# A change to a kernel

A Trainium2 kernel in Tile for eight cores. Each change is traced through the code before it is run; then its result is given, and at the end why.

## The inputs

From the reference program:

~~~python
D_MODEL = 1024
BATCH = 1
SEQ = 512
DEPTH = 2
CHUNK = 64
N_MIXERS = 2
EPS = 1e-6
SSD_EXPAND = 2
SSD_D_INNER = SSD_EXPAND * D_MODEL
SSD_HEAD_DIM = 64
SSD_N_HEADS = SSD_D_INNER // SSD_HEAD_DIM
SSD_N_GROUPS = 8
SSD_HEADS_PER_GROUP = SSD_N_HEADS // SSD_N_GROUPS
SSD_D_STATE = 128
SSD_CONV_W = 4
SSD_BC_DIM = SSD_N_GROUPS * SSD_D_STATE
SSD_CONV_DIM = SSD_D_INNER + 2 * SSD_BC_DIM
SSD_IN_DIM = SSD_D_INNER + SSD_CONV_DIM + SSD_N_HEADS
SC_WIDTH = D_MODEL
SC_CONV_W = 3
FFN_HIDDEN = 2816
FFN_CONV_W = 3
N_SSD_LAYERS = (DEPTH + 1) // 2
N_SC_LAYERS = DEPTH // 2
kernel_name = "hybrid_ssd_shortconv_convffn_sandwich"
_drawn_inputs = setup_float32
def setup_float32(seed: int = 0) -> dict:
    key = jax.random.key(0)
    ks = jax.random.split(key, 20)
    f32 = jnp.float32
    nrm = lambda k, shape, s: jax.random.normal(k, shape, f32) * s
    x = jax.random.normal(ks[0], (BATCH, SEQ, D_MODEL), f32)
    gains = lambda k: 1.0 + nrm(k, (DEPTH, D_MODEL), 0.02)
    dt0 = jnp.exp(jax.random.uniform(ks[8], (N_SSD_LAYERS, SSD_N_HEADS), f32,
                                     np.float32(np.log(1e-3)), np.float32(np.log(1e-1))))
    return {
        "x": x,
        "mix_pre_g": gains(ks[1]),
        "mix_post_g": gains(ks[2]),
        "ffn_pre_g": gains(ks[3]),
        "ffn_post_g": gains(ks[4]),
        "ssd_w_in": nrm(ks[5], (N_SSD_LAYERS, D_MODEL, SSD_IN_DIM), D_MODEL ** -0.5),
        "ssd_conv_w": nrm(ks[6], (N_SSD_LAYERS, SSD_CONV_W, SSD_CONV_DIM), SSD_CONV_W ** -0.5),
        "ssd_conv_b": nrm(ks[7], (N_SSD_LAYERS, SSD_CONV_DIM), 0.01),
        "ssd_dt_bias": dt0 + jnp.log(-jnp.expm1(-dt0)),
        "ssd_A_log": jnp.log(jax.random.uniform(ks[9], (N_SSD_LAYERS, SSD_N_HEADS), f32, 1.0, 16.0)),
        "ssd_D": 1.0 + nrm(ks[10], (N_SSD_LAYERS, SSD_N_HEADS), 0.1),
        "ssd_norm_w": 1.0 + nrm(ks[11], (N_SSD_LAYERS, SSD_D_INNER), 0.02),
        "ssd_w_out": nrm(ks[12], (N_SSD_LAYERS, SSD_D_INNER, D_MODEL), SSD_D_INNER ** -0.5),
        "sc_w_in": nrm(ks[13], (N_SC_LAYERS, D_MODEL, 3 * SC_WIDTH), D_MODEL ** -0.5),
        "sc_conv_w": nrm(ks[14], (N_SC_LAYERS, SC_CONV_W, SC_WIDTH), SC_CONV_W ** -0.5),
        "sc_w_out": nrm(ks[15], (N_SC_LAYERS, SC_WIDTH, D_MODEL), SC_WIDTH ** -0.5),
        "ffn_w_up": nrm(ks[16], (DEPTH, D_MODEL, 2 * FFN_HIDDEN), D_MODEL ** -0.5),
        "ffn_conv_w": nrm(ks[17], (DEPTH, FFN_CONV_W, FFN_HIDDEN), FFN_CONV_W ** -0.5),
        "ffn_conv_b": nrm(ks[18], (DEPTH, FFN_HIDDEN), 0.01),
        "ffn_w_down": nrm(ks[19], (DEPTH, FFN_HIDDEN, D_MODEL), FFN_HIDDEN ** -0.5),
    }
def setup_float32(seed=0):
    import zlib
    import numpy as np
    out = dict(_drawn_inputs(seed))
    spreads = {}
    factors = {'ffn_post_g': 3.155, 'ssd_conv_b': 3.454, 'ffn_conv_b': 6.286}
    for name, (base, spread) in spreads.items():
        noise = np.random.default_rng([zlib.crc32(name.encode()), seed]).standard_normal(out[name].shape)
        drawn = base * np.exp(spread * noise) if base else spread * noise
        out[name] = __import__('jax').numpy.asarray(drawn.astype(out[name].dtype))
    for name, factor in factors.items():
        out[name] = (out[name] * factor).astype(out[name].dtype)
    return out
def setup_inputs():
    return {k: jnp.asarray(v).astype(jnp.bfloat16) for k, v in setup_float32(0).items()}
~~~

## The kernel

This version passes the check below.

~~~python
import concourse.bass as bass
from concourse import mybir
from concourse.masks import make_identity
A = mybir.AluOpType
F = mybir.ActivationFunctionType
BF = mybir.dt.bfloat16
F32 = mybir.dt.float32
ALL = ("core_a", "core_b", "hbm")
RG = [list(range(8))]
EPS = 1e-6
NJ = 4
T = 128
D = 1024
def input_shard_spec():
    return {
        "ssd_w_out": (None, ALL, None),
        "ffn_w_down": (None, ALL, None),
        "sc_w_out": (None, ALL, None),
        "ssd_norm_w": (None, ALL),
        "sc_conv_w": (None, None, ALL),
        "ffn_conv_w": (None, None, ALL),
        "ffn_conv_b": (None, ALL),
        "ssd_dt_bias": (None, ALL),
        "ssd_A_log": (None, ALL),
        "ssd_D": (None, ALL),
    }
def kernel(tc, ins, outs):
    from contextlib import ExitStack
    with ExitStack() as ctx:
        _Kernel(tc, ins, outs, ctx).build()
class _Kernel:
    def __init__(self, tc, ins, outs, ctx):
        self.tc, self.nc, self.ins, self.out = tc, tc.nc, ins, outs[0]
        self.ctx = ctx
        pool = lambda name, bufs, **k: ctx.enter_context(tc.tile_pool(name=name, bufs=bufs, **k))
        self.const = pool("const", 1)
        self.work = pool("work", 2)
        self.small = pool("small", 2)
        self.ps = pool("ps", 2, space=bass.MemoryType.PSUM)
        self.ps1 = pool("ps1", 1, space=bass.MemoryType.PSUM)
    def c(self, name, shape, dt=BF):
        return self.const.tile(shape, dt, name=name)
    def w(self, tag, shape, dt=BF):
        return self.work.tile(shape, dt, name=tag, tag=tag)
    def s(self, tag, shape, dt=F32):
        return self.small.tile(shape, dt, name=tag, tag=tag)
    def p(self, tag, shape, dt=F32):
        return (self.ps if tag in ("u2", "dn") else self.ps1).tile(shape, dt, name="ps_" + tag, tag=tag)
    def constants(self):
        nc = self.nc
        self.ident = self.c("ident", [128, 128])
        make_identity(nc, self.ident[:])
        self.ident4 = self.c("ident4", [4, 4], F32)
        nc.vector.tensor_copy(self.ident4[:], self.ident[0:4, 0:4])
        self.tri = self.c("tri", [128, 128])
        nc.gpsimd.memset(self.tri[:], 1.0)
        nc.gpsimd.affine_select(out=self.tri[:], in_=self.tri[:], compare_op=A.is_ge, fill=0.0, base=0,
                                pattern=[[1, 128]], channel_multiplier=-1)
        self.ones = self.c("ones", [128, 128])
        nc.gpsimd.memset(self.ones[:], 1.0)
        self.epst = self.c("epst", [128, 1], F32)
        nc.vector.memset(self.epst[:], EPS)
        self.sel = self.c("sel", [128, 16])
        with nc.allow_low_precision("0/1 selection matrix, exact"):
            nc.vector.tensor_reduce(out=self.sel[:], in_=self.ident[:].rearrange("p (s t) -> p t s", s=8),
                                    axis=mybir.AxisListType.X, op=A.add)
        self.eps2 = self.c("eps2", [128, 1], F32)
        nc.vector.memset(self.eps2[:], EPS * EPS)
        self.sele = self.c("sele", [128, 16])
        nc.vector.tensor_scalar(self.sele[:], self.sel[:], EPS * D / 2048, None, A.mult)
        self.selc = self.c("selc", [32, 16])
        nc.vector.tensor_tensor(self.selc[:], self.ident[0:32, 0:16], self.ident[0:32, 16:32], A.add)
    def loads(self):
        nc, ins = self.nc, self.ins
        pid = nc.sync.partition_id()
        def ld(out, in_):
            return nc.sync.dma_start(out=out, in_=in_)
        later = self.later = []
        cw, cb = ins["ssd_conv_w"], ins["ssd_conv_b"]
        x = ins["x"]
        self.xo = self.c("xo", [64, D])
        xs = x[0].rearrange("(j t) d -> j t d", j=NJ)[:, bass.ds(pid * 16, 16), :]
        ld(self.xo[:], xs)
        self.pr0 = self.c("pr0", [2, D])
        ld(self.pr0[:], ins["mix_pre_g"][:, :])
        wi = ins["ssd_w_in"][0].rearrange("(k p) c -> p k c", p=128)
        self.wx = self.c("wx", [128, 8, 256])
        self.wb = self.c("wb", [128, 8, 128])
        self.wc = self.c("wc", [128, 8, 128])
        self.wz = self.c("wz", [128, 8, 256])
        self.wdt = self.c("wdt", [128, 8, 32])
        ld(self.wdt[:], wi[:, :, 6144:6176])
        ld(self.wx[:], wi[:, :, bass.ds(pid * 256 + 2048, 256)])
        self.hp = self.c("hp", [128, 3, 4])
        self.prow = self.c("prow", [32, D])
        prow = self.prow
        nc.vector.memset(prow[:], 0.0)
        self.brow = self.c("brow", [128, 512])
        nc.vector.memset(self.brow[:], 0.0)
        ld(self.hp[:, 0, :], ins["ssd_dt_bias"][0:1, :].to_broadcast([128, 4]))
        ld(self.hp[:, 1, :], ins["ssd_A_log"][0:1, :].to_broadcast([128, 4]))
        ld(self.wb[:], wi[:, :, bass.ds(pid * 128 + 4096, 128)])
        ld(self.brow[0:1, 0:256], cb[:, bass.ds(pid * 256, 256)])
        ld(self.brow[0:1, 256:384], cb[:, bass.ds(pid * 128 + 2048, 128)])
        ld(self.brow[0:1, 384:512], cb[:, bass.ds(pid * 128 + 3072, 128)])
        ld(self.wc[:, 0:4, :], wi[:, 0:4, bass.ds(pid * 128 + 5120, 128)])
        ld(self.hp[:, 2, :], ins["ssd_D"][0:1, :].to_broadcast([128, 4]))
        pa = nc.gpsimd.partition_id()
        la = lambda out, in_: nc.gpsimd.dma_start(out=out, in_=in_)
        la(prow[8:12, 0:256], cw[0, :, bass.ds(pa * 256, 256)])
        la(prow[8:12, 256:384], cw[0, :, bass.ds(pa * 128 + 2048, 128)])
        la(prow[8:12, 384:512], cw[0, :, bass.ds(pa * 128 + 3072, 128)])
        def add(out, in_):
            later.append(lambda: ld(out, in_))
        add(self.wc[:, 4:8, :], wi[:, 4:8, bass.ds(pid * 128 + 5120, 128)])
        for k in (0, 4):
            add(self.wz[:, k:k + 4, :], wi[:, k:k + 4, bass.ds(pid * 256, 256)])
        add(prow[13:14, 0:256], ins["ssd_norm_w"][0:1, :])
        for i, n in enumerate(("mix_pre_g", "mix_post_g", "ffn_pre_g", "ffn_post_g")):
            add(prow[2 * i:2 * i + 2, :], ins[n][:, :])
        add(prow[14:17, 0:128], ins["sc_conv_w"][0, :, :])
        add(prow[17:23, 0:352], ins["ffn_conv_w"][:, :, :].rearrange("l t i -> (l t) i"))
        add(prow[23:25, 0:352], ins["ffn_conv_b"][:, :])
        self.wo = self.c("wo", [128, 2, D])
        for b in range(2):
            add(self.wo[:, b, :], ins["ssd_w_out"][0, b * 128:b * 128 + 128, :])
        self.wg, self.wv, self.wd = [], [], []
        self.wsc = self.c("wsc", [128, 8, 3, 128])
        self.wso = self.c("wso", [128, D])
        for l in range(2):
            up = ins["ffn_w_up"][l].rearrange("(k p) c -> p k c", p=128)
            dn = ins["ffn_w_down"][l]
            g = self.c(f"wg{l}", [128, 8, 384])
            v = self.c(f"wv{l}", [128, 8, 384])
            d = self.c(f"wd{l}", [128, 3, D])
            nc.gpsimd.memset(g[:, :, 352:384], 0.0)
            nc.gpsimd.memset(v[:, :, 352:384], 0.0)
            for t, o in ((g, 0), (v, 2816)):
                for k in range(0, 8, 2):
                    add(t[:, k:k + 2, 0:352], up[:, k:k + 2, bass.ds(pid * 352 + o, 352)])
            for b, n in enumerate((128, 128, 96)):
                add(d[0:n, b, :], dn[b * 128:b * 128 + n, :])
            self.wg.append(g)
            self.wv.append(v)
            self.wd.append(d)
            if l == 0:
                ws = ins["sc_w_in"][0].rearrange("(k p) c -> p k c", p=128)
                for i in range(3):
                    for k in (0, 4):
                        add(self.wsc[:, k:k + 4, i, :], ws[:, k:k + 4, bass.ds(pid * 128 + i * 1024, 128)])
                add(self.wso[:], ins["sc_w_out"][0])
    def fetch(self, n, after=True):
        for _ in range(n):
            if self.later:
                i = self.later.pop(0)()
                if after:
                    self.tc.add_manual_dep(
                        i.ins, self.mark.ins.name,
                        mybir.DependencyInfo(mybir.DependencyClass.Sync, mybir.DependencyReason.DATA),
                        reason="pace the weight loads")
    def own_tokens(self):
        with self.tc.high_priority(offset=5000):
            px = self.first_norm()
        self.res = []
        for j in range(NJ):
            q = self.c(f"res{j}", [128, 8, 16], F32)
            self.nc.vector.tensor_copy(q[:], px[:, :, 16 * j:16 * j + 16])
            self.res.append(q)
    def first_norm(self):
        nc = self.nc
        px = self.p("u1", [128, 8, 64], BF)
        for k in range(8):
            nc.tensor.transpose(px[:, k, :], self.xo[:, k * 128:(k + 1) * 128], self.ident[0:64, 0:64])
        pg = self.p("u2", [128, 8, 2], BF)
        for k in range(8):
            nc.tensor.transpose(pg[:, k, :], self.pr0[:, k * 128:(k + 1) * 128], self.ident[0:2, 0:2])
        sq = self.w("sgs", [128, 8, 64])
        nc.scalar.activation(sq[:], px[:], F.Square)
        ss = self.p("ch", [128, 64])[:]
        for k in range(8):
            nc.tensor.matmul(ss, self.ones[:], sq[:, k, :], start=k == 0, stop=k == 7)
        self.warm(4)
        g0 = self.c("g0", [128, 8], F32)
        nc.vector.tensor_copy(g0[:], pg[:, :, 0])
        xg = self.w("sgl", [128, 8, 64], F32)
        nc.vector.tensor_tensor(xg[:], px[:], g0[:].unsqueeze(2).to_broadcast([128, 8, 64]), A.mult)
        r = self.rstd(ss, D, [128, 64], "r0")
        obs = []
        for j in range(NJ):
            ob = self.s(f"ob0{j}", [128, 8, 16], BF)
            t = slice(16 * j, 16 * j + 16)
            i = nc.vector.tensor_tensor(ob[:], xg[:, :, t], r[:, t].unsqueeze(1).to_broadcast([128, 8, 16]), A.mult)
            obs.append(ob)
            if j < 2:
                self.gather(0, j, ob)
            if j == 1:
                self.mark = self.mark0 = i
                self.fetch(1)
        pdt = self.p("sm", [16, 4, 32])
        for j in range(NJ):
            for k in range(8):
                self.mark = nc.tensor.matmul(pdt[:, j, :], obs[j][:, k, :], self.wdt[:, k, :], start=k == 0, stop=k == 7)
        dsnd = self.c("dsnd", [16, 4, 32], F32)
        nc.scalar.copy(dsnd[:], pdt[:])
        cc, sem = self.cc, self.cc.sems[40]
        inc = cc.remote_dma_broadcast_einops(self.dtr[:], dsnd[:], remote_sem=sem,
                                             rearrange="R t j (S h) -> S (R t) j h", sizes={"S": 8, "R": 8})
        cc.wait_inc(sem, inc, acquire=[self.dtr[:]])
        for j in range(2, NJ):
            self.gather(0, j, obs[j])
        return px
    def warm(self, n, tag="cv"):
        scr = self.p(tag, [128, 512])
        for _ in range(n):
            self.nc.tensor.matmul(scr[:].rearrange("p (h l) -> p h l", h=4), self.ident[:],
                                  self.tri[:].unsqueeze(1).to_broadcast([128, 4, 128]), start=True, stop=True)
    def conv_params(self):
        nc = self.nc
        pt = self.p("u2", [128, 4, 32], BF)
        for k in range(4):
            nc.tensor.transpose(pt[:, k, :], self.prow[:, k * 128:(k + 1) * 128], self.ident[0:32, 0:32])
        self.cwt = self.c("cwt", [128, 4, 4], F32)
        nc.vector.tensor_copy(self.cwt[:], pt[:, :, 8:12])
        self.dg = self.c("dg", [128, 16, 128])
        for b in range(4):
            for t in range(4):
                if b == 3:
                    nc.scalar.activation(self.dg[:, 4 * b + t, :], self.ident[:], F.Copy, scale=self.cwt[:, b, t:t + 1])
                else:
                    nc.vector.tensor_scalar(self.dg[:, 4 * b + t, :], self.ident[:], self.cwt[:, b, t:t + 1], None, A.mult)
    def params(self):
        nc = self.nc
        pt = self.p("u2", [128, 8, 32], BF)
        for k in range(8):
            nc.tensor.transpose(pt[:, k, :], self.prow[:, k * 128:(k + 1) * 128], self.ident[0:32, 0:32])
        self.prm = self.c("prm", [128, 8, 32], F32)
        nc.vector.tensor_copy(self.prm[:], pt[:])
        prm = self.prm
        self.g_post = [prm[:, :, 2], prm[:, :, 6], prm[:, :, 3], prm[:, :, 7]]
        self.g_next = [prm[:, :, 4], prm[:, :, 1], prm[:, :, 5], None]
        for b in range(2):
            nc.vector.tensor_scalar(self.wo[:, b, :], self.wo[:, b, :], prm[:, b, 13:14], None, A.mult)
    def rstd(self, ss, n, shape, tag, eps=None):
        nc = self.nc
        l = self.s(tag + "l", shape)
        nc.scalar.activation(l[:], ss, F.Ln, bias=(eps or self.epst)[:], scale=1.0 / n)
        r = self.s(tag + "r", shape)
        nc.scalar.activation(r[:], l[:], F.Exp, scale=-0.5)
        return r
    def gather(self, s, j, ob):
        cc, hr = self.cc, self.hr[s, j]
        sem = cc.sems[16 + s * NJ + j]
        inc = cc.remote_dma_broadcast_einops(hr[:], ob[:].rearrange("p k t -> p (k t)"), remote_sem=sem,
                                             repeat="R p f -> S p R f")
        cc.wait_inc(sem, inc, acquire=[hr[:]])
        hv = hr[:].rearrange("p r (k t) -> p r k t", k=8)
        self.h[s, j] = lambda k: hv[:, :, k, :]
    def dt_all(self):
        nc = self.nc
        nega = self.c("nega", [128, 4], F32)
        self.tc.add_manual_dep(
            nc.scalar.activation(nega[:], self.hp[:, 1, :], F.Exp).ins, self.mark0.ins.name,
            mybir.DependencyInfo(mybir.DependencyClass.Sync, mybir.DependencyReason.DATA), reason="after the first sends")
        nc.vector.tensor_scalar(nega[:], nega[:], -1.0, None, A.mult)
        b44 = lambda v: v.unsqueeze(1).to_broadcast([128, 4, 4])
        sh = [128, 4, 4]
        v = self.c("dtv", sh, F32)
        nc.vector.tensor_tensor(v[:], self.dtr[:], b44(self.hp[:, 0, :]), A.add)
        e = self.c("dte", sh, F32)
        nc.scalar.activation(e[:], v[:], F.Abs)
        nc.scalar.activation(e[:], e[:], F.Exp, scale=-1.0)
        nc.scalar.activation(e[:], e[:], F.Ln, bias=1.0)
        self.dt = self.c("dt", sh, F32)
        nc.vector.scalar_tensor_tensor(self.dt[:], v[:], 0.0, e[:], A.max, A.add)
        a = self.c("dta", sh, F32)
        nc.vector.tensor_tensor(a[:], self.dt[:], b44(nega[:]), A.mult)
        ab = self.ab = self.c("dtab", [128, 2, 16])
        af = a[:].rearrange("p j h -> p (j h)")
        nc.vector.tensor_copy(ab[:, 0, :], af)
        nc.vector.tensor_tensor(ab[:, 1, :], af, ab[:, 0, :], A.subtract)
        pd = self.p("sm", [128, 3, 16])
        for i in range(2):
            nc.tensor.matmul(pd[:, 1, :], self.tri[:], ab[:, i, :], start=i == 0, stop=i == 1)
        for i in range(2):
            nc.tensor.matmul(pd[:, 2, :], self.ones[:], ab[:, i, :], start=i == 0, stop=i == 1)
        nacs = self.nacs = self.c("nacs", [128, 16], F32)
        nc.vector.tensor_scalar(nacs[:], pd[:, 1, :], -1.0, None, A.mult)
        acs = self.c("acsb", [128, 2, 16])
        nc.vector.tensor_copy(acs[:, 0, :], pd[:, 1, :])
        nc.vector.tensor_tensor(acs[:, 1, :], pd[:, 1, :], acs[:, 0, :], A.subtract)
        pt = self.p("u2", [32, 128], BF)
        nc.tensor.transpose(pt[:], acs[:].rearrange("p i c -> p (i c)"), self.ident[:])
        self.acst = self.c("acst", [32, 128])
        nc.vector.tensor_copy(self.acst[:], pt[:])
        self.dec = self.c("dec", [128, 16], F32)
        nc.vector.tensor_tensor(self.dec[:], pd[:, 2, :], nacs[:], A.add)
        nc.scalar.activation(self.dec[:], self.dec[:], F.Exp)
        self.etot = self.c("etot", [128, 16], F32)
        nc.scalar.activation(self.etot[:], pd[:, 2, :], F.Exp)
    def skip(self):
        nc = self.nc
        self.dch = self.c("dch", [128, 2], F32)
        hd = self.hp[:, 2, :].rearrange("p (b e) -> p e b", e=2)
        for e in range(2):
            nc.vector.tensor_copy(self.dch[64 * e:64 * e + 64, :], hd[64 * e:64 * e + 64, e, :])
        self.dgd = self.c("dgd", [128, 2, 128])
        for b in range(2):
            nc.vector.tensor_scalar(self.dgd[:, b, :], self.ident[:], self.dch[:, b:b + 1], None, A.mult)
    def decay(self, j):
        nc = self.nc
        rb = self.p("dn", [128, 4, 128])
        for hd in range(4):
            c = 4 * j + hd
            nc.tensor.matmul(rb[:, hd, :], self.selc[:, c:c + 1].to_broadcast([32, 128]), self.acst[:], start=hd == 0,
                             stop=True, skip_group_check=True)
        et = None
        if j > 0:
            et = self.c(f"et{j}", [128, 4, 128])
            nc.scalar.activation(et[:], rb[:], F.Exp)
        lf = self.w("sgl", [128, 4, 128], F32)
        nc.vector.tensor_tensor(lf[:], rb[:], self.nacs[:, 4 * j:4 * j + 4].unsqueeze(2).to_broadcast([128, 4, 128]), A.add)
        nc.vector.tensor_scalar(lf[:], lf[:], 0.0, None, A.min)
        lt = self.c(f"lt{j}", [128, 4, 128])
        nc.scalar.activation(lt[:], lf[:], F.Exp)
        self.ssd[j] = (et, lt)
    def sigmoid(self, src, shape, tag):
        nc = self.nc
        n = shape[1]
        e = self.w("sge", [128, 4, 128])[:, 0:n, :]
        nc.scalar.activation(e, src, F.Exp, scale=-1.0)
        nc.vector.tensor_scalar(e, e, 1e18, None, A.min)
        l = self.w("sgl", [128, 4, 128], F32)[:, 0:n, :]
        nc.scalar.activation(l, e, F.Ln, bias=1.0)
        sg = self.w("sgs", [128, 4, 128])[:, 0:n, :]
        nc.scalar.activation(sg, l, F.Exp, scale=-1.0)
        return sg
    def conv(self, out, buf, src, taps, w, bias):
        nc = self.nc
        for b in range(src.shape[1]):
            nc.scalar.activation(out[:, b, :], src[:, b, :], F.Identity, scale=w(b, taps - 1),
                                 bias=0.0 if bias is None else bias(b))
        for b in range(src.shape[1]):
            for t in range(taps - 1):
                nc.vector.scalar_tensor_tensor(out[:, b, :], buf[:, b, t:t + T], w(b, t), out[:, b, :], A.mult, A.add)
    def padded(self, key, j, blocks, pad):
        nc = self.nc
        t = self.w(f"pad{key}", [128, blocks, pad + T])
        if j == 0:
            nc.gpsimd.memset(t[:, :, 0:pad], 0.0)
        else:
            nc.gpsimd.tensor_copy(t[:, :, 0:pad], self.prev[key][:, :, T:T + pad])
        self.prev[key] = t
        return t
    def in_proj(self, dst, wt, h):
        for k in range(8):
            self.mark = self.nc.tensor.matmul(dst, wt(k), h(k), start=k == 0, stop=k == 7)
    def ssd_x(self, j):
        nc = self.nc
        h = self.h[0, j]
        pa = self.p("ch" if j == 1 else "u1", [128, 4, 128])
        for b, wt in enumerate((self.wx[:, :, 0:128], self.wx[:, :, 128:256], self.wb[:], self.wc[:])):
            self.in_proj(pa[:, b, :], lambda k: wt[:, k, :], h)
        xb = self.padded("ssd", j, 4, 3)
        nc.scalar.copy(xb[:, :, 3:], pa[:])
        self.mid.setdefault((0, j), {})["xb"] = xb
    def ssd_z(self, j):
        nc = self.nc
        pz = self.p("u2", [128, 2, 128])
        for b in range(2):
            self.in_proj(pz[:, b, :], lambda k: self.wz[:, k, b * 128:b * 128 + 128], self.h[0, j])
            if b == 0:
                yield
        zs = self.sigmoid(pz[:], [128, 2, 128], "sz")
        zg = self.w("zg", [128, 2, 128])
        nc.vector.tensor_tensor(zg[:], pz[:], zs, A.mult)
        self.mid.setdefault((0, j), {})["zg"] = zg
        yield
    def ssd_conv(self, j):
        nc, xb = self.nc, self.mid[0, j]["xb"]
        cv = self.p("cv", [128, 4, 128])
        for b in range(4):
            for t in range(4):
                nc.tensor.matmul(cv[:, b, :], self.dg[:, 4 * b + t, :], xb[:, b, t:t + T], start=t == 0, stop=False)
            nc.tensor.matmul(cv[:, b, :], self.brow[:, b * 128:b * 128 + 128], self.ones[:], start=False, stop=True)
        sg = self.sigmoid(cv[:], [128, 4, 128], "sx")
        xs = self.w("xs", [128, 4, 128])
        nc.vector.tensor_tensor(xs[:], cv[:], sg, A.mult)
        self.mid[0, j]["xs"] = xs
    def ssd_b(self, j):
        nc, m = self.nc, self.mid[0, j]
        et, lt = self.ssd[j]
        xs = m["xs"]
        sm = m["sm"] = self.p("sm", [128, 400])
        cb = sm[:, 0:128]
        nc.tensor.matmul(cb, xs[:, 2, :], xs[:, 3, :], start=True, stop=True)
        tr = self.p("u2", [128, 3, 128], BF)
        for b in range(3):
            nc.tensor.transpose(tr[:, b, :], xs[:, b, :], self.ident[:])
        xdt = m["xdt"] = self.w("xdt", [128, 4, 64])
        nc.vector.tensor_tensor(xdt[:], tr[:, 0:2, :].rearrange("p b (e q) -> p (b e) q", e=2),
                                self.dt[:, j, :].unsqueeze(2).to_broadcast([128, 4, 64]), A.mult)
        cm = self.w("cbm", [128, 128])
        nc.vector.tensor_tensor(cm[:], cb, self.tri[:], A.mult)
        pl = m["pl"] = self.w("pl", [128, 4, 128])
        nc.vector.tensor_tensor(pl[:], lt[:], cm[:].unsqueeze(1).to_broadcast([128, 4, 128]), A.mult)
        if j > 0:
            ct = m["ct"] = self.w("ct", [128, 4, 128])
            nc.vector.tensor_tensor(ct[:], et[:], xs[:, 3:4, :].to_broadcast([128, 4, 128]), A.mult)
        if 0 < j < NJ - 1:
            sd = m["sd"] = self.w("stated", [128, 4, 64], F32)
            nc.gpsimd.tensor_tensor(sd[:], self.state[:],
                                    self.etot[:, 4 * j:4 * j + 4].unsqueeze(2).to_broadcast([128, 4, 64]), A.mult)
        if j < NJ - 1:
            bt = m["bt"] = self.w("bt", [128, 128])
            nc.scalar.copy(bt[:], tr[:, 2, :])
            xdd = m["xdd"] = self.w("xdd", [128, 4, 64])
            nc.gpsimd.tensor_tensor(xdd[:], xdt[:], self.dec[:, 4 * j:4 * j + 4].unsqueeze(2).to_broadcast([128, 4, 64]),
                                    A.mult)
    def ssd_y(self, j):
        nc, m = self.nc, self.mid[0, j]
        xs, xdt, pl = m["xs"], m["xdt"], m["pl"]
        y = self.p("u2", [128, 2, 128])
        for b in range(2):
            nc.tensor.matmul(y[:, b, :], self.dgd[:, b, :], xs[:, b, :], start=b == 0, stop=False, skip_group_check=True)
        for hd in range(4):
            o = y[64 * (hd % 2):64 * (hd % 2) + 64, hd // 2, :]
            nc.tensor.matmul(o, xdt[:, hd, :], pl[:, hd, :], start=False, stop=j == 0, skip_group_check=True)
            if j > 0:
                nc.tensor.matmul(o, self.stateb[:, hd, :], m["ct"][:, hd, :], start=False, stop=True,
                                 skip_group_check=True)
        if j < NJ - 1:
            sn = m["sm"][:, 128:384].rearrange("p (h q) -> p h q", h=4)
            nc.tensor.matmul(m["sm"][:, 128:384], m["bt"][:], m["xdd"][:].rearrange("p h q -> p (h q)"), start=True,
                             stop=True)
            st = self.w("state", [128, 4, 64], F32)
            if j == 0:
                nc.vector.tensor_copy(st[:], sn)
            else:
                sd = m["sd"]
                nc.vector.tensor_tensor(st[:], sd[:], sn, A.add)
            sb = self.w("stateb", [128, 4, 64])
            nc.gpsimd.tensor_copy(sb[:], st[:])
            self.state, self.stateb = st, sb
        u = m["u"] = self.w("u", [128, 2, 128])
        nc.vector.tensor_tensor(u[:], y[:], m["zg"][:], A.mult)
        uq = m["uq"] = self.w("uq", [128, 2, 128])
        nc.vector.tensor_tensor(uq[:], u[:], u[:], A.mult)
    def ssd_o(self, j):
        nc, m = self.nc, self.mid[0, j]
        return self.down(0, j, [(m["u"][:, b, :], self.wo[:, b, :]) for b in range(2)], (m["sm"][:, 384:385], m["uq"]))
    def ffn_g(self, s, j):
        nc, l = self.nc, s // 2
        pg = self.p("u1", [128, 3, 128])
        for b in range(3):
            self.in_proj(pg[:, b, :], lambda k: self.wg[l][:, k, b * 128:b * 128 + 128], self.h[s, j])
        gb = self.padded(f"ffn{l}", j, 3, 2)
        nc.scalar.copy(gb[:, :, 2:], pg[:])
        cv = self.w("fcv", [128, 3, 128])
        self.conv(cv, gb, pg, 3, lambda b, t: self.prm[:, b, 17 + 3 * l + t:18 + 3 * l + t],
                  lambda b: self.prm[:, b, 23 + l:24 + l])
        self.mid[s, j] = {"cv": cv, "sg": self.sigmoid(cv[:], [128, 3, 128], "fs")}
    def ffn_v(self, s, j):
        nc, l, m = self.nc, s // 2, self.mid[s, j]
        pv = self.p("u2", [128, 3, 128])
        for b in range(3):
            self.in_proj(pv[:, b, :], lambda k: self.wv[l][:, k, b * 128:b * 128 + 128], self.h[s, j])
            if b == 1:
                yield
        gv = self.w("fgv", [128, 3, 128])
        nc.vector.tensor_tensor(gv[:], m["cv"][:], pv[:], A.mult)
        hid = m["hid"] = self.w("fhid", [128, 3, 128])
        nc.vector.tensor_tensor(hid[:], gv[:], m["sg"], A.mult)
        yield
    def ffn_d(self, s, j):
        hid, wd = self.mid[s, j]["hid"], self.wd[s // 2]
        return self.down(s, j, [(hid[0:n, b, :], wd[0:n, b, :]) for b, n in enumerate((128, 128, 96))])
    def sc_i(self, j):
        nc = self.nc
        pc = self.p("u1", [128, 128])
        self.in_proj(pc[:], lambda k: self.wsc[:, k, 1, :], self.h[2, j])
        gg = self.w("scg", [128, 128])
        nc.scalar.copy(gg[:], pc[:])
        ub = self.padded("sc", j, 1, 2)
        yield
        pv = self.p("cv", [128, 128])
        self.in_proj(pv[:], lambda k: self.wsc[:, k, 2, :], self.h[2, j])
        nc.vector.tensor_tensor(ub[:, 0, 2:], gg[:], pv[:], A.mult)
        cv = self.w("sccv", [128, 1, 128])
        self.conv(cv, ub, ub[:, :, 2:], 3, lambda b, t: self.prm[:, b, 14 + t:15 + t], None)
        self.mid[2, j] = cv
        yield
    def sc_g(self, j):
        nc = self.nc
        pb = self.p("u2", [128, 128])
        self.in_proj(pb[:], lambda k: self.wsc[:, k, 0, :], self.h[2, j])
        hid = self.w("schid", [128, 128])
        nc.vector.tensor_tensor(hid[:], self.mid[2, j][:, 0, :], pb[:], A.mult)
        self.mid[2, j] = hid
        yield
    def sc_d(self, j):
        return self.down(2, j, [(self.mid[2, j][:], self.wso[:])])
    def down(self, s, j, pairs, ssq=None):
        nc, cc = self.nc, self.cc
        extra = 8 if s == 0 else 0
        snd = self.w("snd", [128, D + 8])[:, 0:D + extra]
        for n in range(2):
            dn = self.p("dn", [128, 512])
            for b, (l, r) in enumerate(pairs):
                nc.tensor.matmul(dn[:], l, r[:, n * 512:n * 512 + 512], start=b == 0, stop=b == len(pairs) - 1)
            if (s, j) == (3, NJ - 1):
                half = snd[:, n * 512:n * 512 + 512]
                nc.vector.tensor_copy(half[:, 0:224], dn[:, 0:224])
                nc.scalar.copy(half[:, 224:512], dn[:, 224:512])
                dst = self.rv[s, j][:, n * 512:n * 512 + 512]
                sem = cc.sems[(s * NJ + j, 41)[n]]
                inc = cc.remote_dma_broadcast_einops(dst, half, remote_sem=sem, rearrange="R (S t) d -> S (R t) d",
                                                     sizes={"S": 8, "R": 8})
                cc.wait_inc(sem, inc, acquire=[dst])
                yield
            elif n == 0:
                nc.scalar.copy(snd[:, 0:512], dn[:])
                yield
                if ssq is not None:
                    sp, uq = ssq
                    for b in range(2):
                        nc.tensor.matmul(sp, uq[:, b, :], self.ones[:, 0:1], start=b == 0, stop=b == 1)
                    nc.vector.tensor_copy(snd[:, D:D + extra], sp.to_broadcast([128, extra]))
            else:
                nc.vector.tensor_copy(snd[:, 512:1024], dn[:])
        if (s, j) == (3, NJ - 1):
            return
        rv = self.rv[s, j]
        sem = cc.sems[s * NJ + j]
        inc = cc.remote_dma_broadcast_einops(rv[:], snd, remote_sem=sem, rearrange="R (S t) d -> S (R t) d",
                                             sizes={"S": 8, "R": 8})
        cc.wait_inc(sem, inc, acquire=[rv[:]])
        yield
    def chain(self, s, j):
        nc, cc = self.nc, self.cc
        rv = self.rv[s, j]
        ch = self.p("ch", [128, 10, 16])
        mt = ch[:, 0:8, :]
        for k in range(8):
            nc.tensor.matmul(mt[:, k, :], rv[:, k * 128:k * 128 + 128], self.sel[:], start=True, stop=True)
        sq = self.s("csq", [128, 8, 16], BF)
        nc.scalar.activation(sq[:], mt, F.Square)
        mg = self.s("cmg", [128, 8, 16])
        bc = lambda g: g.unsqueeze(2).to_broadcast([128, 8, 16])
        rbc = lambda r: r[:].unsqueeze(1).to_broadcast([128, 8, 16])
        nc.vector.tensor_tensor(mg[:], mt, bc(self.g_post[s]), A.mult)
        yield
        st = (ch if s == 0 else self.p("sm", [128, 10, 16]))[:, 8:10, :]
        for k in range(8):
            nc.tensor.matmul(st[:, 0, :], self.ones[:], sq[:, k, :], start=k == 0, stop=k == 7 and s > 0)
        if s == 0:
            nc.tensor.matmul(st[:, 0, :], rv[:, D:D + 1].to_broadcast([128, 128]), self.sele[:], start=False, stop=True)
        r1 = self.rstd(st[:, 0, :], D, [128, 16], "c1", self.eps2 if s == 0 else self.epst)
        nc.vector.tensor_tensor(mg[:], mg[:], rbc(r1), A.mult)
        res = self.res[j]
        if s < 3:
            nc.vector.tensor_tensor(res[:], res[:], mg[:], A.add)
            sq2 = self.s("csq2", [128, 8, 16], BF)
            nc.scalar.activation(sq2[:], res[:], F.Square)
            yield
            if s > 0:
                st = self.p("sm", [128, 10, 16])[:, 8:10, :]
            xg = self.s("cxg", [128, 8, 16])
            nc.vector.tensor_tensor(xg[:], res[:], bc(self.g_next[s]), A.mult)
            for k in range(8):
                nc.tensor.matmul(st[:, 1, :], self.ones[:], sq2[:, k, :], start=k == 0, stop=k == 7)
            r2 = self.rstd(st[:, 1, :], D, [128, 16], "c2")
            ob = self.s("cob", [128, 8, 16], BF)
            nc.vector.tensor_tensor(ob[:], xg[:], rbc(r2), A.mult)
            self.gather(s + 1, j, ob)
        else:
            ob = self.s("cob", [128, 8, 16], BF)
            nc.vector.tensor_tensor(ob[:], res[:], mg[:], A.add)
            yield
            ot = self.w("snd", [128, D + 8])
            pos = [self.p(t, [16, 4, 128], BF) for t in ("cv", "sm")]
            for k in range(8):
                nc.tensor.transpose(pos[k // 4][:, k % 4, :], ob[:, k, :], self.ident[:])
            for i in range(2):
                src = ot[0:16, 512 * i:512 * i + 512]
                pin = pos[i][:].rearrange("p k t -> p (k t)")
                nc.vector.tensor_copy(src[:, 0:288], pin[:, 0:288])
                nc.scalar.copy(src[:, 288:512], pin[:, 288:512])
                q = 16 * (2 * j + i)
                dst = self.last[q:q + 16]
                sem = cc.sems[32 + 2 * j + i]
                inc = cc.remote_dma_broadcast_einops(dst, src, remote_sem=sem, repeat="R p f -> S p R f")
                cc.wait_inc(sem, inc, acquire=[dst])
                o = self.out[0, j * T:(j + 1) * T, 512 * i:512 * i + 512]
                nc.sync.dma_start(out=o.rearrange("(r p) d -> p r d", p=16), in_=dst)
        yield
    def build(self):
        nc, tc = self.nc, self.tc
        self.h, self.ssd, self.mid, self.prev = {}, {}, {}, {}
        nc.scalar.preload_act_table_set("natural_log_exp_and_others")
        self.constants()
        self.loads()
        self.rv, self.hr = {}, {}
        self.last = self.c("last", [128, 8, 512])
        for s in range(4):
            for j in range(NJ):
                self.rv[s, j] = self.c(f"rv{s}{j}", [128, D + (8 if s == 0 else 0)])
                self.hr[s, j] = self.c(f"hr{s}{j}", [128, 8, 128])
        self.dtr = self.c("dtr", [128, 4, 4], F32)
        shared = [t[:] for t in (self.dtr, *self.rv.values(), *self.hr.values(), self.last)]
        with tc.collective(replica_groups=RG, shared_outs=shared, sems=42) as cc:
            self.cc = cc
            with tc.manual_schedule(engines={mybir.EngineType.PE, mybir.EngineType.Pool}):
                self.order()
    def order(self):
        N = 4 * NJ
        tc = self.tc
        chains, gens = {}, {}
        def C(n):
            if n not in chains:
                chains[n] = self.chain(*divmod(n, NJ))
            with tc.high_priority(offset=400):
                next(chains[n])
        def G(key, make):
            if key not in gens:
                gens[key] = make()
            next(gens[key])
        def F1(n):
            s, j = divmod(n, NJ)
            G(("f1", n), lambda: self.ssd_z(j) if s == 0 else self.sc_g(j) if s == 2 else self.ffn_v(s, j))
        def F0(n):
            s, j = divmod(n, NJ)
            if s == 0:
                self.ssd_x(j)
            elif s == 2:
                G(("f0", n), lambda: self.sc_i(j))
            else:
                self.ffn_g(s, j)
        def O(n):
            s, j = divmod(n, NJ)
            G(("o", n), lambda: self.ssd_o(j) if s == 0 else self.sc_d(j) if s == 2 else self.ffn_d(s, j))
        DC = self.decay
        def hot(f, j):
            with tc.high_priority(offset=300):
                f(j)
        B = lambda j: hot(self.ssd_b, j)
        Y = lambda j: hot(self.ssd_y, j)
        V = self.ssd_conv
        self.own_tokens()
        self.fetch(2)
        self.warm(1)
        self.conv_params()
        F0(0)
        F0(1)
        self.fetch(4)
        V(0)
        self.dt_all()
        DC(0)
        F1(0)
        F1(0)
        self.skip()
        self.fetch(4)
        DC(1)
        F0(2)
        self.fetch(2)
        B(0)
        DC(2)
        V(1)
        self.params()
        Y(0)
        self.fetch(2)
        F1(1)
        F1(1)
        O(0)
        O(0)
        self.fetch(2)
        B(1)
        F0(3)
        DC(3)
        self.fetch(2)
        V(2)
        Y(1)
        C(0)
        F1(2)
        F1(2)
        self.fetch(2)
        O(1)
        C(0)
        O(1)
        B(2)
        C(0)
        V(3)
        self.fetch(2)
        Y(2)
        F1(3)
        C(1)
        F1(3)
        self.fetch(2)
        F0(4)
        O(2)
        C(1)
        O(2)
        self.fetch(3)
        B(3)
        C(1)
        F1(4)
        Y(3)
        C(2)
        F1(4)
        self.fetch(2)
        O(3)
        C(2)
        O(3)
        def ffn(n):
            F0(n)
            self.fetch(2)
            C(n - 3)
            F1(n)
            C(n - 2)
            F1(n)
            C(n - 2)
            self.fetch(1)
            O(n - 1)
            O(n - 1)
        for n in (5, 6):
            ffn(n)
        F0(7)
        C(4)
        self.fetch(3)
        O(6)
        O(6)
        F1(7)
        C(5)
        F1(7)
        C(5)
        for n in (8, 9, 10, 11):
            F0(n)
            self.fetch(1)
            C(n - 3)
            if n > 8:
                C(n - 2)
            O(n - 1)
            O(n - 1)
            C(n - 2)
            F0(n)
            self.fetch(1)
            if n == 8:
                C(n - 2)
            F1(n)
        for n in (12, 13, 14):
            ffn(n)
        with tc.high_priority(offset=450):
            F0(15)
        C(12)
        with tc.high_priority(offset=450):
            F1(15)
        C(13)
        with tc.high_priority(offset=450):
            F1(15)
        C(13)
        O(14)
        O(14)
        with tc.high_priority(offset=450):
            O(15)
            O(15)
        C(13)
        C(14)
        C(14)
        self.warm(3, "u1")
        C(14)
        C(15)
        C(15)
        self.warm(3, "u1")
        C(15)
~~~

## The check

Each version is built for the chip and then run in the instruction-level simulator with its race detector on. The run must end, and the outputs must be finite and agree with the reference within bounds. A version can fail by a data race, a semaphore race, a deadlock, NaN or inf, wrong values, a read of memory that it has not written, or a refusal by the build. The simulator fills memory that was never written with NaN and refuses most reads of bytes that still belong to an earlier tile. Tile gives a tile its slot at its first write; tiles of one tag take their slots in the order in which the code first writes them, while other ready work may be reordered; a deadlock over slots is found when the kernel is built. The race detector takes semaphore waits and drains, with what follows from them, as order. Queue order serves between TensorE's matmuls and transposes, except in the row-tile case below; on another engine it does not order a compute instruction's write after an earlier compute instruction's read, whatever the distance. It also counts as data races, when nothing orders them, two engines on one PSUM bank and 32-partition quadrant, reads included; two matmuls from different row tiles of one tiling mode into one bank and quadrant; and two Pool instructions in which different Q7 cores both read or both write the same 16 partitions, the cores being counted from each operand's start partition. A wait on an engine's compute instruction covers its earlier compute instructions. Most reads of SBUF or PSUM bytes last written under another tensor's name are refused, padding included.

## Change 1, to the kernel above

~~~diff
--- before.py
+++ after.py
@@ -78,11 +78,11 @@
         later = self.later = []
         cw, cb = ins["ssd_conv_w"], ins["ssd_conv_b"]
         x = ins["x"]
-        self.xo = self.c("xo", [64, D])
+        self.xo = self.w("snd", [128, D + 8])[0:64, 0:D]
         xs = x[0].rearrange("(j t) d -> j t d", j=NJ)[:, bass.ds(pid * 16, 16), :]
-        ld(self.xo[:], xs)
-        self.pr0 = self.c("pr0", [2, D])
-        ld(self.pr0[:], ins["mix_pre_g"][:, :])
+        ld(self.xo, xs)
+        self.pr0 = self.w("snd", [128, D + 8])[0:2, 0:D]
+        ld(self.pr0, ins["mix_pre_g"][:, :])
         wi = ins["ssd_w_in"][0].rearrange("(k p) c -> p k c", p=128)
         self.wx = self.c("wx", [128, 8, 256])
         self.wb = self.c("wb", [128, 8, 128])
@@ -97,6 +97,8 @@
         nc.vector.memset(prow[:], 0.0)
         self.brow = self.c("brow", [128, 512])
         nc.vector.memset(self.brow[:], 0.0)
+        self.frow = self.c("frow", [128, 2, 384])
+        nc.gpsimd.memset(self.frow[:], 0.0)
         ld(self.hp[:, 0, :], ins["ssd_dt_bias"][0:1, :].to_broadcast([128, 4]))
         ld(self.hp[:, 1, :], ins["ssd_A_log"][0:1, :].to_broadcast([128, 4]))
         ld(self.wb[:], wi[:, :, bass.ds(pid * 128 + 4096, 128)])
@@ -121,6 +123,8 @@
         add(prow[14:17, 0:128], ins["sc_conv_w"][0, :, :])
         add(prow[17:23, 0:352], ins["ffn_conv_w"][:, :, :].rearrange("l t i -> (l t) i"))
         add(prow[23:25, 0:352], ins["ffn_conv_b"][:, :])
+        for l in range(2):
+            add(self.frow[0:1, l, 0:352], ins["ffn_conv_b"][l:l + 1, :])
         self.wo = self.c("wo", [128, 2, D])
         for b in range(2):
             add(self.wo[:, b, :], ins["ssd_w_out"][0, b * 128:b * 128 + 128, :])
@@ -233,6 +237,7 @@
         pt = self.p("u2", [128, 8, 32], BF)
         for k in range(8):
             nc.tensor.transpose(pt[:, k, :], self.prow[:, k * 128:(k + 1) * 128], self.ident[0:32, 0:32])
+        self.dgf = self.c("dgf", [128, 9, 128])
         self.prm = self.c("prm", [128, 8, 32], F32)
         nc.vector.tensor_copy(self.prm[:], pt[:])
         prm = self.prm
@@ -448,6 +453,10 @@
     def ssd_o(self, j):
         nc, m = self.nc, self.mid[0, j]
         return self.down(0, j, [(m["u"][:, b, :], self.wo[:, b, :]) for b in range(2)], (m["sm"][:, 384:385], m["uq"]))
+    def ffn_diag(self, l, i):
+        b, t = divmod(i, 3)
+        self.nc.gpsimd.tensor_scalar(self.dgf[:, i, :], self.ident[:], self.prm[:, b, 17 + 3 * l + t:18 + 3 * l + t], None,
+                                     A.mult)
     def ffn_g(self, s, j):
         nc, l = self.nc, s // 2
         pg = self.p("u1", [128, 3, 128])
@@ -455,10 +464,24 @@
             self.in_proj(pg[:, b, :], lambda k: self.wg[l][:, k, b * 128:b * 128 + 128], self.h[s, j])
         gb = self.padded(f"ffn{l}", j, 3, 2)
         nc.scalar.copy(gb[:, :, 2:], pg[:])
+        if (s, j) in ((1, 0), (3, NJ - 1)):
+            yield
+            cv = self.p("cv", [128, 3, 128])
+            for b in range(3):
+                nc.tensor.matmul(cv[:, b, :], self.frow[:, l, b * 128:b * 128 + 128], self.ones[:], start=True, stop=False)
+                for t in range(3):
+                    nc.tensor.matmul(cv[:, b, :], self.dgf[:, 3 * b + t, :], gb[:, b, t:t + T], start=False, stop=t == 2)
+            sg = self.sigmoid(cv[:], [128, 3, 128], "fs")
+            gv = self.w("fcv", [128, 3, 128])
+            nc.vector.tensor_tensor(gv[:], cv[:], sg, A.mult)
+            self.mid[s, j] = {"cv": gv, "sg": None}
+            yield
+            return
         cv = self.w("fcv", [128, 3, 128])
         self.conv(cv, gb, pg, 3, lambda b, t: self.prm[:, b, 17 + 3 * l + t:18 + 3 * l + t],
                   lambda b: self.prm[:, b, 23 + l:24 + l])
         self.mid[s, j] = {"cv": cv, "sg": self.sigmoid(cv[:], [128, 3, 128], "fs")}
+        yield
     def ffn_v(self, s, j):
         nc, l, m = self.nc, s // 2, self.mid[s, j]
         pv = self.p("u2", [128, 3, 128])
@@ -466,9 +489,13 @@
             self.in_proj(pv[:, b, :], lambda k: self.wv[l][:, k, b * 128:b * 128 + 128], self.h[s, j])
             if b == 1:
                 yield
+        hid = m["hid"] = self.w("fhid", [128, 3, 128])
+        if m["sg"] is None:
+            nc.vector.tensor_tensor(hid[:], m["cv"][:], pv[:], A.mult)
+            yield
+            return
         gv = self.w("fgv", [128, 3, 128])
         nc.vector.tensor_tensor(gv[:], m["cv"][:], pv[:], A.mult)
-        hid = m["hid"] = self.w("fhid", [128, 3, 128])
         nc.vector.tensor_tensor(hid[:], gv[:], m["sg"], A.mult)
         yield
     def ffn_d(self, s, j):
@@ -634,7 +661,7 @@
             elif s == 2:
                 G(("f0", n), lambda: self.sc_i(j))
             else:
-                self.ffn_g(s, j)
+                G(("f0", n), lambda: self.ffn_g(s, j))
         def O(n):
             s, j = divmod(n, NJ)
             G(("o", n), lambda: self.ssd_o(j) if s == 0 else self.sc_d(j) if s == 2 else self.ffn_d(s, j))
@@ -661,11 +688,13 @@
         self.fetch(4)
         DC(1)
         F0(2)
-        self.fetch(2)
+        self.fetch(4)
         B(0)
         DC(2)
         V(1)
         self.params()
+        for i in range(9):
+            self.ffn_diag(0, i)
         Y(0)
         self.fetch(2)
         F1(1)
@@ -698,14 +727,15 @@
         F0(4)
         O(2)
         C(1)
+        F0(4)
         O(2)
         self.fetch(3)
+        F1(4)
+        F1(4)
         B(3)
         C(1)
-        F1(4)
         Y(3)
         C(2)
-        F1(4)
         self.fetch(2)
         O(3)
         C(2)
@@ -713,6 +743,9 @@
         def ffn(n):
             F0(n)
             self.fetch(2)
+            if n < 8:
+                for i in range(3):
+                    self.ffn_diag(1, 3 * (n - 5) + i)
             C(n - 3)
             F1(n)
             C(n - 2)
@@ -724,6 +757,8 @@
         for n in (5, 6):
             ffn(n)
         F0(7)
+        for i in range(6, 9):
+            self.ffn_diag(1, i)
         C(4)
         self.fetch(3)
         O(6)
@@ -752,6 +787,7 @@
             F0(15)
         C(12)
         with tc.high_priority(offset=450):
+            F0(15)
             F1(15)
         C(13)
         with tc.high_priority(offset=450):
~~~

### Trace

1. Hunks in order.
   - `loads`: `xo` and `pr0` become slices of two `snd` tiles (work pool, 2 slots, [128, 1032] bf16).
   - `frow` [128, 2, 384] is new: memset on Pool, with two deferred loads into row 0.
   - `params`: `dgf` [128, 9, 128] is created.
   - `ffn_diag`: a new Pool `tensor_scalar` writing one `dgf` block.
   - `ffn_g`: now a generator; for (1,0) and (3,3) the convolution runs on TensorE in PSUM tag `cv`.
   - `ffn_v`: a branch for `sg` None; `hid` is created earlier.
   - `order`: `F0` goes through `G`; one fetch grows from 2 to 4; `ffn_diag` calls are added; a second `F0(4)` and a second `F0(15)` appear; both `F1(4)` move before `B(3)`.

2. `snd` slots. `ld(self.xo, xs)` is the first write of the first tile and `ld(self.pr0, ...)` of the second, so both slots are taken. Does a third `snd` tile need a slot before these are freed? The readers are the transposes `self.xo[:, k * 128:(k + 1) * 128]` and `self.pr0[...]` in `first_norm`. The next `snd` is in `down(0, 0)`, first written by `nc.scalar.copy(snd[:, 0:512], dn[:])` in `O(0)`, much later in PE order. The transposes depend on nothing from `O(0)`, so no cycle forms.

3. Bytes of those slots. The xo DMA covers rows 0–63, columns 0–1023, and the transposes read exactly those; `pr0` covers rows 0–1 and is read there. Do later `snd` tiles read leftovers? For s = 0, columns 0:512, 512:1024 and 1024:1032 are written before the send; for s > 0 only `[:, 0:1024]` is sent; `ot` reads rows 0–15 after writing them. Nothing stale is read. Taking `self.xo[:, ...]` from a slice is the same form as `snd[:, 0:512]`, where `snd` is itself a slice.

4. Deferred loads. The list is wc (1), wz (2–3), norm (4), gains (5–8), sc_conv (9), ffn_conv_w (10), ffn_conv_b (11), frow (12–13), wo (14–15), wg0 (16–19), wv0 (20–23), wd0 (24–26), wsc (27–32), wso (33), then layer 1. Is `wo` fetched before `params` scales it? Fetches before `params` are 1 + 2 + 4 + 4 + 4 = 15, which ends exactly on `wo`. After that, 2 each makes 17, 19, 21, 23, 25, 27 before `F0(4)`, then 30 before the moved `F1(4)`. wg0 ends at 19 and wv0 at 23, so both are present. Later counts shift by the same two entries on both sides.

5. `frow` contents. `nc.gpsimd.memset(self.frow[:], 0.0)` covers everything; row 0 columns 0:352 get `ffn_conv_b[l:l + 1, :]`, 352 wide per core since 2816 / 8 = 352. Both frow loads are issued before `F0(4)`. As stationary operand against `ones`, the K sum leaves bias[channel] for every token; columns 352–383 give zero. Tile orders the memset, DMA and matmul.

6. `ffn_diag` indices. `divmod(i, 3)` gives b, t; i = 0 is (0,0), i = 4 is (1,1), i = 8 is (2,2). The matmul uses `self.dgf[:, 3 * b + t, :]`, which matches. The column `17 + 3 * l + t` matches prow rows 17–22 `"(l t) i"`. prow beyond column 352 in those rows is zero from its memset. The operands are all SBUF, so Pool, which cannot reach PSUM, is legal here; the [128,1] fp32 scalar has the form used on VectorE. All blocks start at partition 0, so each Q7 core keeps its own 16 partitions in every instruction.

7. Reuse of `dgf`. Layer 0 blocks are written right after `params()`, which writes `prm`. Layer 1 blocks are written at n = 5 (0–2), n = 6 (3–5) and after `F0(7)` (6–8). Could layer 1 overwrite before layer 0 is read? The only layer-0 readers are the second `F0(4)`, traced earlier, so Tile makes the Pool writes wait for those matmuls. PE gets there without needing a later Pool instruction. At n = 12 to 14 the guard `n < 8` writes nothing, so `F0(15)` reads all nine layer-1 blocks.

8. Generator trips. n = 4: first `F0` stops after the copy into `gb`; the second sets `mid` and yields; then `F1(4)` twice. n = 5, 6, 7, 12, 13, 14: one `next` runs to the final `yield` with `mid` set. n = 15: two `F0` before the first `F1(15)`. Is any `next` past the end? `ffn_v` yields once at b == 1 and once more in either branch, for two `F1` calls. No StopIteration and no missing `mid`.

9. PSUM numerics in `cv`. [128,3,128] fp32 is 1536 bytes, inside one bank. For each b the group is frow with start, then taps 0, 1, 2 with stop on the last, finished before the next b starts. A later start clears only bits of completed groups; the Trainium skill's PSUM page says data is not cleared. Tap reads `gb[:, b, t:t + T]` span 0..129 of width 130; columns 0–1 come from Pool and 2–129 from the ACT copy. Math: silu(conv) stored in `gv`, then times `pv`; this equals the old product. Tap weights and bias are bf16 inputs, so the diagonals are exact; the last tap now sees bf16 `gb` instead of fp32 `pg`, a rounding as small as the others.

10. `cv` has one slot. Before `F0(4)` its user is `V(3)`, whose readers are the sigmoid and the `xs` multiply; `xs(3)` needs the slot of `xs(1)`, used up by `Y(1)`. Next after it is `sc_i` at n = 8. At the end: `C(12)`'s third step writes `pos` in `cv` and `sm`, then `F0(15)`'s conv, then `C(13)`'s third. Can PE stall forever on the evacuation of `pos`? That needs an `ot` slot in `snd`, freed by the send of an earlier `down` already issued in program order. The conv's readers (`sge`, `sgl`, `sgs`, then `gv` in `fcv`) need slots whose users at n = 13 and 14 were finished by their `F1`. It closes without a cycle.

11. Moved `F1(4)`. Order on `u2` (two slots): pz(3), pv(4), tr(3), y(3). tr(3) waits for zg(3), whose slot came from zg(1), read in `Y(1)`. y(3) waits for `hid`, which reads `gv` and pv(4), both independent of `B(3)`. `sm` for `B(3)` still follows the second `O(2)`, the last user of sm(2). `F0(4)` needs `hr[1, 0]`, sent in `C(0)`'s third step earlier. No cycle appears.

12. Engine rules. `gv` takes one PSUM and one SBUF input, and `hid` likewise, within the one-PSUM-input limit of the skill's PSUM page. All inputs start at partition 0, one quadrant. SBUF per partition: minus 2048 and 2048, plus 1536 and 2304, net minus 256 bytes.

13. Weighing: the riskiest new access is `F0(15)`'s conv in the single `cv` slot between two chains' transposes; it closes by `nc.vector.tensor_copy(src[:, 0:288], pin[:, 0:288])` and its ACT partner, which release the slot without anything later. The `dgf` rewrite is tracked by Tile. The remaining doubt is scheduler behaviour around the reordered slots. The forecast is a pass.

Verdict before the run: it passes the check (chance of passing: 87 in 100).

### Result

The version passed the check.

## Why change 1 passed

A near version read memory that it had not written, or went out of bounds:

~~~text
concourse.bass_interp.WorkerFailure: Worker process crashed during simulation: 1 (exit code 1), 2 (exit code 1), 3 (exit code 1), 4 (exit code 1), 5 (exit code 1), 6 (exit code 1), 7 (exit code 1), 8 (exit code 1)
Worker 1 raised RuntimeError: Attempt to read data for sbuf tensor wo_165 (id: 26) accessed memory that's uninitialized
(The other workers' errors are in this exception's `raised`, and on stderr.)
~~~

From that version to this one:

~~~diff
--- before.py
+++ after.py
@@ -689,5 +689,5 @@
         DC(1)
         F0(2)
-        self.fetch(2)
+        self.fetch(4)
         B(0)
         DC(2)
~~~

The place where the change could most easily have broken is the paced weight loads. `fetch` pops `later` in order, and the change inserts two entries, `add(self.frow[0:1, l, 0:352], ...)`, ahead of the two `wo` loads. Those move from entries 12–13 to entries 14–15.

`params` then reads and rewrites `self.wo[:, b, :]` through `nc.vector.tensor_scalar`. Before that call the passing version pops 1 (in `first_norm`) + 2 + 4 + 4 + 4 = 15 entries, so it ends exactly on the second `wo` load. Tile orders the scaling after those loads because they are already traced.

The near version keeps `self.fetch(2)` there and pops 13, ending on the second `frow` load. Neither `wo` load has been traced when `params` scales `wo`, so nothing has written it and nothing makes the scaling wait. The message names this tensor: `wo_165`, memory "that's uninitialized". In the kernel before the change the same 13 pops sufficed, because without `frow` the `wo` loads were entries 12–13.

The deciding rule is that a deferred load must be issued in program order before the first reader that needs what it loads. It comes from the code, and the check's refusal of unwritten memory shows it in the message.

The trace in hindsight. Step 4 decided it: it asks "Is `wo` fetched before `params` scales it?", lists `wo` as entries 14–15 and counts 1 + 2 + 4 + 4 + 4 = 15, which recounts correctly. Its later totals, 27 before `F0(4)` and 30 before the moved `F1(4)`, also hold. Step 13 names the single `cv` slot as the riskiest access, while the near version failed at the fetch count that step 4 had closed. The pass settles for the simulator the doubt left in step 13 about "scheduler behaviour around the reordered slots"; it settles nothing about the chip.

To carry over. When entries are inserted into an ordered queue of deferred loads, recount the pops issued before the first reader of every later entry, above all where the old count ended exactly on that entry.
